# A change to a kernel

A Trainium2 kernel in raw Bass. Each change is traced through the code before it is run; then its result is given, and at the end why.

## The inputs

From the reference program:

~~~python
D_MODEL = 1024
BATCH = 1
SEQ = 256
DEPTH = 2
CTX_LEN = 256
GRID_W = 64
N_MOD = 9
D_FF = 2816
NORM_EPS = 1e-6
RWKV_HEAD = 64
D_RWKV = 3 * D_MODEL // 4
RWKV_HEADS = D_RWKV // RWKV_HEAD
DECAY_RANK = 64
ICLR_RANK = 64
GATE_RANK = 128
DECAY_SCALE = 0.606531
GN_EPS = 64e-5
D_FOURIER = D_MODEL // 4
FOURIER_GROUPS = 4
FOURIER_GROUP = D_FOURIER // FOURIER_GROUPS
D_A_IN = 3 * D_RWKV + DECAY_RANK + ICLR_RANK + GATE_RANK
D_EVEN_IN = D_A_IN + D_FOURIER
D_MIX_EVEN = D_RWKV + D_FOURIER
D_CONV = 3 * D_MODEL // 4
CONV_WIDTH = 31
POOL_WIDTHS = (2, 4, 8, 16)
D_POOL = D_MODEL // 4
POOL_GROUP = D_POOL // len(POOL_WIDTHS)
D_ODD_IN = 2 * D_CONV + D_POOL
D_MIX_ODD = D_CONV + D_POOL
HEAD_DIM = 64
ATTN_GROUPS = ((128, 1), (512, 4), (2048, 16))
N_GROUPS = len(ATTN_GROUPS)
HEADS_PER_GROUP = 6
N_ATTN_HEADS = N_GROUPS * HEADS_PER_GROUP
ATTN_WIDTH = N_ATTN_HEADS * HEAD_DIM
ATTN_OUT_WIDTH = HEADS_PER_GROUP * HEAD_DIM
NUM_BUCKETS = 32
MAX_DISTANCE = 2048
def setup_inputs(seed=0):
    out = dict(first_inputs(seed))
    for name, value in second_inputs(seed + 1).items():
        if name != "x":
            out[name + "_2"] = value
    return out
def setup_inputs(seed=0):
    import zlib
    import numpy as np
    out = dict(_drawn_inputs(seed))
    spreads = {}
    factors = {'ctx': 3.959,
     'c_ctx': 5.756,
     'e_k_k': 7.526,
     'e_gn_w': 7.342,
     'e_gn_b': 28.0,
     'o_conv_b': 8.0,
     'o_cnorm_g': 6.131,
     'o_pool_scale': 4.365,
     'rel_bias_2': 8.0,
     'b_in_2': 8.0}
    for name, (base, spread) in spreads.items():
        noise = np.random.default_rng([zlib.crc32(name.encode()), seed]).standard_normal(out[name].shape)
        drawn = base * np.exp(spread * noise) if base else spread * noise
        out[name] = __import__('jax').numpy.asarray(drawn.astype(out[name].dtype))
    for name, factor in factors.items():
        out[name] = (out[name] * factor).astype(out[name].dtype)
    return out
~~~

## The kernel

This version passes the check below. Parts that the changes do not touch are left out, as marked.

~~~python
from contextlib import ExitStack, contextmanager
import numpy as np
import concourse.bass as bass
from concourse import mybir
F32 = mybir.dt.float32
ALU = mybir.AluOpType
ACT = mybir.ActivationFunctionType
AX_X = mybir.AxisListType.X
P = 128
D = 1024
KD = D // P
SEQ = 256
DFF = 2816
KF = DFF // P
RW = 768
KR = RW // P
# ... lines 17 to 19 left out
CONVW = 31
POOLW = (2, 4, 8, 16)
LAT = SEQ // P
BOTH_TILES = range(6, 19)
HEADS = 6
GROUPS = ((128, 1), (512, 4), (2048, 16))
RET_H = 4
ALPHA = 4 ** 0.25
NEG = -1.0e30
RING = 4
SLOT = 2048
DOWN_SLOT = 11 * P
STREAM = []
ADA_TILES = 72
ADA_PAIRS = 2 * ADA_TILES // 2
ADA_RING = 8
ADA_FIRST = 8
ADA_ORDER = tuple(range(KD, 2 * KD)) + tuple(range(KD)) + tuple(range(2 * KD, 2 * ADA_TILES))
# ... lines 38 to 59 stand in the diff
    table, slot, group = {}, 0, 0
    for name, slots, per_group, cut, matrix, layer, col in STREAM:
        st = Stage()
        st.slots, st.per_group, st.cut, st.matrix, st.layer, st.col = slots, per_group, cut, matrix, layer, col
        st.first, st.group = slot, group
        table[name] = st
        slot, group = slot + slots, group + slots // per_group
    return table
ST = place_stages()
VEC = {}
# ... lines 70 to 74 left out
    VEC[_name] = (_at, _n)
    _at += _n
NVEC = _at
# ... lines 78 to 81 left out
    def step(self, name):
        engine = name.split(".")[0]
        assert name not in self.found, name
        self.count[engine] = self.count.get(engine, 0) + 1
        self.found[name] = [self.count[engine], 0]
        if engine in self.open:
            self.open[engine].append(name)
        return self.sems[engine], 1
    def past(self, name, i=0):
        if self.known is None:
            return self.sems[name.split(".")[0]], 1
        at, per = self.known[name]
        return self.sems[name.split(".")[0]], (at + per * i if per else at)
    @contextmanager
    def loop(self, eng, engine, turns):
        start = self.count.get(engine, 0)
        self.open[engine] = []
        with eng.Fori(0, turns) as i:
            yield i
        per = self.count.get(engine, 0) - start
        for name in self.open.pop(engine):
            self.found[name][1] = per
        self.count[engine] = start + per * turns
# ... lines 105 to 109 left out
        self.pos = (st.first + j) % RING
        self.turn = (st.first + j) // RING + i
        g = j // st.per_group
        self.group = st.group + g + (RING // st.per_group) * i
        self.par = (st.group + g) % 2
        self.opens = j % st.per_group == 0
        self.closes = j % st.per_group == st.per_group - 1
        self.half = j % st.per_group
        self.item = g + (RING // st.per_group) * i
def program(nc, A, known):
    S = Steps(known)
    step, past = S.step, S.past
    with ExitStack() as ctx:
        def sb(name, *shape):
            return ctx.enter_context(nc.sbuf_tensor(name, [P, *shape], F32))
        def sem(name):
            return ctx.enter_context(nc.semaphore(name))
        ring = sb("ring", RING, SLOT)
        h = sb("h", 2, KD, SEQ)
        y = sb("y", 2, KD, SEQ)
        vec = sb("vec", NVEC)
        mod = sb("mod", 2, NMOD, KD, 2)
        gain = sb("gain", 2, 3, KD, 2)
        gate = sb("gate", 2, 3, KD, 2)
        ones = sb("ones", P)
        blk = sb("blk", P)
        ident = sb("ident", P)
        rs = sb("rs", 2, SEQ)
        sg = sb("sg", 2, 2 * SEQ)
        arena_floats = 36500
        arena = sb("arena", arena_floats)
        ps = ctx.enter_context(nc.psum_tensor("ps", [P, 8, 512], F32))
        cursor = [0]
        def take(*shape):
            n = int(np.prod(shape))
            ap = arena[:, cursor[0]:cursor[0] + n]
            cursor[0] += n
            assert cursor[0] <= arena_floats, (cursor[0], shape)
            letters = "abcde"[:len(shape)]
            if len(shape) > 1:
                ap = ap.rearrange(f"p ({' '.join(letters)}) -> p {' '.join(letters)}",
                                  **dict(zip(letters[1:], shape[1:])))
            return ap
        def V(name, k=0, n=1):
            at = VEC[name][0]
            if isinstance(k, int):
                return vec[:, at + k:at + k + n]
            return vec[:, bass.ds(k + at, n)]
        for e in ("pe", "dve", "act", "pool"):
            S.sems[e] = sem(f"{e}_step")
        cond_in = sem("cond_in")
        ada_landed = [sem(f"ada{k}_landed") for k in range(ADA_RING)]
# ... lines 162 to 167 stand in the diff
        pool_in = sem("pool_params_in")
        two_in = sem("block_two_params_in")
        bias_out = sem("bias_out")
        strips_in = sem("strips_in")
        brow_in = sem("brow_in")
        out_done = sem("out_done")
        def slots(eng, engine, name, peel=False):
            st = ST[name]
            full, rest = divmod(st.slots, RING)
            begin = 0
            if peel or full == 1:
                for j in range(RING):
                    s = Slot(st, 0, j)
                    s.key = f"{name}_p{j}"
                    yield s
                begin = 1
            if full - begin > 0:
                with S.loop(eng, engine, full - begin) as i:
                    for j in range(RING):
                        s = Slot(st, i + begin, j)
                        s.i, s.key = i, f"{name}_{j}"
                        yield s
            for j in range(rest):
                s = Slot(st, full, j)
                s.i, s.key = 0, f"{name}_r{j}"
                yield s
        def slots_flat(name):
            st = ST[name]
            for j in range(st.slots):
                s = Slot(st, 0, 0)
                s.i, s.l, s.n, s.key = 0, j, st.first + j, f"{name}_u{j}"
                s.pos, s.turn = (st.first + j) % RING, (st.first + j) // RING
                g = j // st.per_group
                s.group, s.par, s.item = st.group + g, (st.group + g) % 2, g
# ... lines 202 to 207 stand in the diff
        z_f = take(2, SEQ)
        omu, hmu, omka = take(20), take(20), take(6)
        masks_at = cursor[0]
# ... lines 211 to 224 left out
        cursor[0] = big_at
# ... lines 226 to 252 left out
        cursor[0] = 0
        u_pad = take(KR, SEQ + CONVW - 1)
        u_acc = take(KR, SEQ)
        u_sq = take(KR, SEQ)
# ... lines 257 to 259 left out
        pool_at = cursor[0]
        band = take(4, 2, SEQ)
# ... lines 262 to 271 stand in the diff
        ada_products = take(2, D)
        cursor[0] = 0
# ... lines 274 to 286 left out
        cursor[0] = scratch_at
# ... lines 288 to 294 left out
        def tile_of(s, m, n=SEQ):
            return ps[:, s.par, m * SEQ:(m + 1) * SEQ] if n == SEQ else ps[:, 2 * s.par + m, 0:n]
# ... lines 297 to 321 left out
        def landed_by(name, s):
            return 16 * (s.turn + 1)
# ... lines 324 to 340 left out
        def _(pool):
# ... lines 342 to 361 left out
            for p in range(-1, UNITS):
# ... lines 363 to 368 left out
                if unit(p + 1):
                    if (p + 1) % 2 == 0 and p > 0:
                        pool.wait_ge(*past(f"pe.up{(p + 1) // 2}"))
                        pool.dma_start(ups, A["ups"][(p + 1) // 2 + 1]).then_inc(ups_in, 16)
                    elif p == -1:
                        pool.wait_ge(*past("pe.up0"))
                        pool.dma_start(ups, A["ups"][1]).then_inc(ups_in, 16)
# ... lines 376 to 378 left out
                    level_of(p + 1, 0)
                    if unit(p):
# ... lines 381 to 404 stand in the diff
            def linear(name, x, n, kts=KD, tiles=2, rows=P):
                st = ST[name]
                for s in slots(pe, "pe", name):
                    pe.wait_ge(landed[s.pos], landed_by(name, s))
                    if s.opens:
                        pe.wait_ge(psum_free, s.group + 1)
                    for m in range(tiles):
# ... lines 412 to 418 left out
                    last.then_inc(slots_used, 1)
            def linear_tok(name, x):
                for s in slots(pe, "pe", name):
# ... lines 422 to 427 left out
                    last.then_inc(slots_used, 1)
# ... lines 429 to 434 left out
            def norm(name, segs):
                sum_tiles(f"{name}_sum", [y[:, 0:segs, k, :] for k in range(KD)],
                          seg2(4)[:, 0:segs], lambda k: f"act.{name}_sq{k // 4}" if k % 4 == 0 else None)
                pe.wait_ge(*past(f"act.{name}_y"))
            def ffn(name, x, n):
                linear(name + "_gu", x, n)
# ... lines 441 to 446 stand in the diff
            pe.wait_ge(mats_in, 48)
            norm("n0", 2)
            ffn("f1_0", y2, 512)
            norm("n1", 2)
            for s in slots_flat("e_in"):
                pe.wait_ge(landed[s.pos], landed_by("e_in", s))
                pe.wait_ge(psum_free, s.group + 1)
                for m in range(2):
                    both = 2 * s.l + m in BOTH_TILES
# ... lines 456 to 459 left out
                last.then_inc(slots_used, 1)
            pe.wait_ge(psum_free, released("e_out"))
# ... lines 462 to 718 left out
            for p in range(-1, UNITS + 2):
                for lev in range(1, LEVELS):
# ... lines 721 to 725 left out
                    between(p, 2 * lev)
                if unit(p):
                    halves_x(p)
                between(p, 2 * LEVELS - 1)
                if unit(p):
                    halves_t(p)
                between(p, 2 * LEVELS)
# ... lines 733 to 746 stand in the diff
                              start=(k == 0), stop=(k == CONVW - 1))
                last.then_inc(*step(f"pe.conv{n}"))
            pe.wait_ge(pool_in, 16)
# ... lines 750 to 760 left out
            sum_tiles("cn_sum", [u_sq[:, k] for k in range(KR)], ps[:, 4, 0:SEQ],
                      lambda k: "act.cn_sq" if k == 0 else None)
            pe.wait_ge(*past("act.cn_y"))
# ... lines 764 to 770 stand in the diff
                .then_inc(*step("pe.dist"))
            for l in range(2):
                if l == 0:
                    pe.wait_ge(*past("act.n6_y"))
                linear(f"qk_a{l}", h1, SEQ)
                linear_tok(f"v_a{l}", h1)
                def half_slot(s, name, m, by_token):
                    if m == 0:
                        pe.wait_ge(landed[s.pos], landed_by(name, s))
                        pe.wait_ge(psum_free, s.group + 1)
# ... lines 781 to 884 left out
                linear(f"rp{l}", lambda k: g_r[:, k], SEQ, kts=16, tiles=1)
                pe.wait_ge(psum_free, released(f"out{l}"))
                linear(f"out{l}", y1, SEQ)
                def layer_norm(name):
                    sum_tiles(f"{name}_mean", [h[:, 0, k] for k in range(KD)], ps[:, 4, 0:SEQ], lambda k: None)
                    sum_tiles(f"{name}_var", [h[:, 0, k] for k in range(KD)], ps[:, 5, 0:SEQ],
                              lambda k: f"act.{name}_sq" if k == 0 else None)
# ... lines 892 to 899 stand in the diff
            f = nc.scalar.activation
            def norm(name, before, segs, l, idx, final=False):
                act.wait_ge(psum_free, released(before))
# ... lines 903 to 908 left out
                for k in range(KD):
                    if name == "n0":
                        act.wait_ge(*past(f"dve.ada_sum{ada_sum_of(ADA_FIRST + k)}"))
                    act.wait_ge(*past(f"dve.{name}_y{k}"))
                    if final:
                        last = f(h[:, 0, k], y[:, 0, k], ACT.Copy)
                    else:
                        for sgm in range(segs):
# ... lines 917 to 926 stand in the diff
            f(cond, cond, ACT.Silu).then_inc(*step("act.cond"))
            act.wait_ge(vec_in, 16)
            act.wait_ge(x_in, 16)
            norm("n0", "f1_0_gu", 2, 0, 0)
            for s in slots_flat("f1_0_gu"):
                act.wait_ge(slots_used, s.n + 1)
                f(sg[:, s.par], ps[:, 2 * s.par, :], ACT.Silu).then_inc(*step(f"act.{s.key}"))
            norm("n1", "e_in", 2, 0, 1)
            act.wait_ge(psum_free, released("e_out"))
# ... lines 936 to 938 left out
            for c in range(LAT):
                act.wait_ge(*past(f"pe.four_c{c}"))
                f(four[:, c].rearrange("p a b -> p (a b)"), ps[:, 4 + c, :], ACT.Copy).then_inc(*step(f"act.four_c{c}"))
            act.wait_ge(*past("pe.four_t"))
            f(y[:, 0, 6:8, :].rearrange("p a b -> p (a b)"), ps[:, 0, :], ACT.Copy).then_inc(*step("act.four_out"))
            flat = lambda ap: ap.rearrange("p h c t -> p (h c t)")
# ... lines 945 to 1039 left out
            for p in range(-1, UNITS + 2):
                for lev in range(1, LEVELS + 1):
# ... lines 1042 to 1050 left out
                    if lev == 5:
                        rhs_copy(p - 1, 3)
                        if unit(p):
# ... lines 1054 to 1062 stand in the diff
                f(sig_b[:, s.par], tile_of(s, 1), ACT.Sigmoid).then_inc(*step(f"act.{s.key}"))
            act.wait_ge(*past("pe.pool"))
            f(p_ch[0:64].rearrange("p a b -> p (a b)"), ps[0:64, 5:7, :].rearrange("p a b -> p (a b)"), ACT.Copy) \
# ... lines 1066 to 1068 left out
                .then_inc(*step("act.cn_sq"))
            act.wait_ge(*past("pe.cn_sum"))
            f(rs[:, 0], ps[:, 4, 0:SEQ], ACT.Sqrt, bias=V("eps6"), scale=1.0 / RW).then_inc(*step("act.cn_std"))
# ... lines 1072 to 1078 stand in the diff
            act.wait_ge(bias_out, 16)
            act.dma_start(strip, strips).then_inc(strips_in, 16)
            for l in range(2):
# ... lines 1082 to 1109 left out
                for i in range(HALVES + 1):
                    _, h_o, h_m, h_v, _, _ = retention_at(i)
                    if i and i % 2 == 0:
# ... lines 1113 to 1116 left out
                        else:
                            pair = gates[:, 2 * at - 16:2 * at - 14]
# ... lines 1119 to 1131 left out
                def layer_norm(name, which):
# ... lines 1133 to 1135 left out
                    f(rs[:, 0], ps[:, 5, 0:SEQ], ACT.Sqrt, bias=V("eps5"), scale=1.0 / D).then_inc(*step(f"act.{name}_std"))
                    for k in range(KD):
                        act.wait_ge(*past(f"dve.{name}_y{k}"))
                        last = f(h[:, 0, k], h[:, 0, k], ACT.Identity, bias=V("ln", (4 * l + 2 * which + 1) * KD + k))
                    last.then_inc(*step(f"act.{name}_y" if (l, which) != (1, 1) else "act.final"))
# ... lines 1141 to 1147 stand in the diff
            tt, ts, stt = nc.vector.tensor_tensor, nc.vector.tensor_scalar, nc.vector.scalar_tensor_tensor
            links = [0]
# ... lines 1150 to 1154 left out
            def norm(name, segs, gains):
                v.wait_ge(*past(f"act.{name}_std"))
                nc.vector.reciprocal(rs[:, 0:segs], rs[:, 0:segs]).then_inc(*step(f"dve.{name}_rstd"))
                v.wait_ge(*past(f"dve.{name}_rstd"))
                for k in range(KD):
# ... lines 1160 to 1171 stand in the diff
                        continue
                    v.wait_ge(slots_used, s.n + 1)
                    for m in range(tiles):
                        k = tiles * s.item + m
                        for sgm in range(segs):
                            at = (3 * l + which) * 2 * KD
                            hv = h[:, sgm, bass.ds(k, 1), :].rearrange("p a b -> p (a b)")
                            assert segs == 1
# ... lines 1180 to 1185 stand in the diff
            nc.vector.memset(rs[:], 0.0).then_inc(psum_free, 2)
            nc.vector.memset(mod[:], 0.0).then_inc(*step("dve.mod_zero"))
# ... lines 1188 to 1190 left out
            def adaln(count):
                for n in range(ada_at[0], min(ada_at[0] + count, 2 * ADA_TILES)):
                    l, col = divmod(ADA_ORDER[n], ADA_TILES)
# ... lines 1194 to 1445 left out
            for p in range(-1, UNITS + 2):
# ... lines 1447 to 1473 left out
                minus_u(before, 3)
                fill(p, 11)
                if own:
                    joined(p)
                chunk_out(before, 3)
# ... lines 1479 to 1490 stand in the diff
            for s in slots(v, "dve", "o_in"):
                v.wait_ge(*past(f"act.{s.key}", s.i))
                tt(u_pad[:, bass.ds(s.l, 1), 15:15 + SEQ].rearrange("p a b -> p (a b)"), tile_of(s, 0),
                   sig_b[:, s.par], ALU.mult).then_inc(psum_free, 1)
            for s in slots(v, "dve", "o_q"):
                v.wait_ge(slots_used, s.n + 1)
                nc.vector.tensor_copy(q_tok, tiles_of(s)).then_inc(psum_free, 1)
            v.wait_ge(psum_free, released("o_out"))
# ... lines 1499 to 1518 left out
            v.wait_ge(*past("dve.cn_rstd"))
            for k in range(KR):
# ... lines 1521 to 1529 stand in the diff
            def biased(name, dst, at):
                for s in slots(v, "dve", name):
                    v.wait_ge(slots_used, s.n + 1)
                    for m in range(2):
                        last = ts(dst[:, bass.ds(2 * s.l + m, 1), :], tiles_of(s)[:, m:m + 1],
                                  V("b_in", at + m + 2 * s.l), None, ALU.add)
                    last.then_inc(psum_free, 1)
            def biased_tok(name, dst, at):
                for s in slots(v, "dve", name):
                    v.wait_ge(slots_used, s.n + 1)
                    row = brow[:, bass.ds(at + 256 * s.l, 256)]
                    tt(dst[:, :, bass.ds(256 * s.l, 256)], tiles_of(s),
                       row.unsqueeze(1).to_broadcast([P, 2, 256]), ALU.add).then_inc(psum_free, 1)
            for l in range(2):
# ... lines 1544 to 1547 left out
                def score(n):
# ... lines 1549 to 1551 left out
                    src = ps[:, 2:4, :].rearrange("p a (g t) -> p (a g) t", t=SEQ)[:, 0:3, 0:width]
# ... lines 1553 to 1647 left out
                def add_scaled(name, tiles):
                    for s in slots(v, "dve", name):
                        if not s.closes:
                            continue
                        v.wait_ge(slots_used, s.n + 1)
                        hv = h[:, 0, bass.ds(tiles * s.item, tiles), :]
                        stt(hv, hv, ALPHA, tiles_of(s)[:, 0:tiles], ALU.mult, ALU.add) \
                            .then_inc(psum_free, 1)
                def layer_norm(name, which):
                    v.wait_ge(*past(f"pe.{name}_mean"))
                    stt(y[:, 0], ps[:, 4, 0:SEQ].unsqueeze(1).to_broadcast([P, KD, SEQ]), -1.0 / D, h[:, 0],
                        ALU.mult, ALU.add).then_inc(*step(f"dve.{name}_cen"))
# ... lines 1660 to 1662 left out
                    for k in range(KD):
                        stt(h[:, 0, k], y[:, 0, k], V("ln", (4 * l + 2 * which) * KD + k), rs[:, 0], ALU.mult, ALU.mult) \
# ... lines 1665 to 1675 stand in the diff
def _trace(nc, shapes, known):
    A = {k: nc.dram_tensor(f"in_{k}", s, F32, kind="ExternalInput").ap() for k, s in shapes.items()}
    A["out"] = nc.dram_tensor("out_0", (P, KD, SEQ), F32, kind="ExternalOutput").ap()
    A["scratch"] = nc.dram_tensor("dist_scratch", (18, P, 512), F32, kind="Internal").ap()
    return {name: tuple(at) for name, at in program(nc, A, known).found.items()}
def _constants():
# ... lines 1682 to 1692 left out
    pair = np.stack([np.stack([s < t, s <= t]), np.stack([s > t, s >= t])]).astype(float)
    reset = np.broadcast_to((np.arange(P) > 0).astype(float), (P, 4, P))
    own = np.concatenate([levels[:, :, 0:64, 0:64], levels[:, :, 64:, 64:]], 2)
    out["masks"] = np.concatenate([own.transpose(2, 0, 1, 3).reshape(P, -1), pair.transpose(2, 0, 1, 3).reshape(P, -1),
                                   reset.reshape(P, -1), np.tile(np.eye(64), (2, 1))], 1).astype(f)
# ... lines 1698 to 1702 left out
    half = P
# ... lines 1704 to 1726 left out
def _layout(x):
    f = np.float32
    tiles = lambda a: np.ascontiguousarray(np.asarray(a, f).reshape(-1, P).T)
    twice = lambda a: np.repeat(tiles(a), 2, 1)
    b_feat, b_rows = [], []
    for l in range(2):
        b = np.asarray(x["b_in_2"][l], f)
        at = np.cumsum([0, 1152, 1152, 1152, 1024, 1024, 2048, 2048, 1024, 1024])
# ... lines 1735 to 1738 left out
    cols = np.asarray(x["ada_w"], f).transpose(0, 2, 1).reshape(2 * ADA_TILES, P, D)[list(ADA_ORDER)]
    arrays["ada_t"] = cols.reshape(ADA_PAIRS, 2, P, D).transpose(0, 2, 1, 3)
    arrays["cond"] = np.concatenate([np.asarray(x["c"][0], f), np.asarray(x["c_ctx"], f)])[None]
    for name, n_slots, per_group, cut, matrix, layer, col in STREAM:
        w = np.asarray(x[matrix][layer], f)
        w = w.reshape(-1, P, w.shape[1])
        if cut == "cols" and name[:3] == "v_a":
            w = np.concatenate([w[:, :, col:col + 1152], np.zeros((KD, P, P), f)], 2)
            laid = w.reshape(KD, P, n_slots, 256).transpose(2, 1, 0, 3)
        elif cut == "cols":
            laid = w[:, :, col:col + 256 * n_slots].reshape(KD, P, n_slots, 256).transpose(2, 1, 0, 3)
        elif cut == "pair":
            other = w[:, :, col:] if isinstance(col, int) else np.asarray(x[col][layer], f).reshape(KD, P, -1)
            two = np.stack([a[:, :, 0:P * n_slots].reshape(KD, P, n_slots, P) for a in (w, other)])
# ... lines 1753 to 1758 stand in the diff
            laid = w.reshape(3, P, n_slots, 256).transpose(2, 1, 0, 3)
        arrays[f"w_{name}"] = laid.reshape(n_slots, P, SLOT_USED[cut])
    vec = np.zeros((P, NVEC), f)
    def put(name, a):
        at, n = VEC[name]
        vec[:, at:at + n] = a
# ... lines 1765 to 1774 left out
    put("ln", np.concatenate([tiles(x[n + "_2"][l]) for l in range(2) for n in ("ln1_g", "ln1_b", "ln2_g", "ln2_b")], 1))
# ... lines 1776 to 1779 left out
    both = np.stack([np.asarray(x["x"][0], f), np.asarray(x["ctx"][0], f)])
# ... lines 1781 to 1783 left out
        cols = slice(t * P, (t + 1) * P)
# ... lines 1785 to 1801 left out
    inputs = {k: np.asarray(v) for k, v in inputs.items()}
# ... lines 1803 to 1805 left out
    for _ in range(2):
# ... lines 1807 to 1811 left out
~~~

## The check

Each version is built for the chip and then run in the instruction-level simulator with its race detector on. The run must end, and the outputs must be finite and agree with the reference within bounds. A version can fail by a data race, a semaphore race, a deadlock, NaN or inf, wrong values, a read of memory that it has not written, or a refusal by the build. The simulator fills memory that was never written with NaN and refuses most reads of bytes that still belong to an earlier tile. The race detector takes semaphore waits and drains, with what follows from them, as order. Queue order serves between TensorE's matmuls and transposes, except in the row-tile case below; on another engine it does not order a compute instruction's write after an earlier compute instruction's read, whatever the distance. It also counts as data races, when nothing orders them, two engines on one PSUM bank and 32-partition quadrant, reads included; two matmuls from different row tiles of one tiling mode into one bank and quadrant; and two Pool instructions in which different Q7 cores both read or both write the same 16 partitions, the cores being counted from each operand's start partition. A wait on an engine's compute instruction covers its earlier compute instructions. Most reads of SBUF or PSUM bytes last written under another tensor's name are refused, padding included.

## Change 1, to the kernel above

~~~diff
--- before.py
+++ after.py
@@ -38,22 +38,26 @@
 ADA_GU, ADA_DOWN = 3, 4
 def _ffn(name, gate_up, up, down, l):
     return [(name + "_gu", 22, 1, "pair", gate_up, l, up), (name + "_down", 16, 2, "down", down, l, 0)]
+def _seven(name, gate_up, up, down, l):
+    return [(name + "_gu", 22, 1, "quarters", gate_up, l, up), (name + "_down", 12, 3, "quarters_down", down, l, 0)]
+SEVEN = ("f2_0", "f1_1", "f2_1", "fx_0", "fx_1")
 STREAM += _ffn("f1_0", "ffn1_w_gu", DFF, "ffn1_w_down", 0)
 STREAM += [("e_in", 11, 1, "cols", "e_w_in", 0, 0), ("e_out", 4, 1, "cols", "e_w_out", 0, 0)]
-STREAM += _ffn("f2_0", "ffn2_w_gu", DFF, "ffn2_w_down", 0) + _ffn("f1_1", "ffn1_w_gu", DFF, "ffn1_w_down", 1)
+STREAM += _seven("f2_0", "ffn2_w_gu", DFF, "ffn2_w_down", 0) + _seven("f1_1", "ffn1_w_gu", DFF, "ffn1_w_down", 1)
 STREAM += [("o_in", 6, 1, "pair", "o_w_in", 0, RW), ("o_q", 1, 1, "cols", "o_w_in", 0, 2 * RW),
            ("o_out", 4, 1, "cols", "o_w_out", 0, 0)]
-STREAM += _ffn("f2_1", "ffn2_w_gu", DFF, "ffn2_w_down", 1)
+STREAM += _seven("f2_1", "ffn2_w_gu", DFF, "ffn2_w_down", 1)
 for _l in range(2):
     STREAM += [(f"qk_a{_l}", 9, 1, "cols", "w_in_2", _l, 0), (f"v_a{_l}", 5, 1, "cols", "w_in_2", _l, 2304),
                (f"qk_r{_l}", 8, 1, "cols", "w_in_2", _l, 3456), (f"v_r{_l}", 8, 1, "cols", "w_in_2", _l, 5504),
                (f"g_r{_l}", 8, 1, "cols", "w_in_2", _l, 7552), (f"gate{_l}", 8, 1, "cols", "w_in_2", _l, 9600),
                (f"ap{_l}", 4, 1, "flat", "w_attn_proj_2", _l, 0), (f"rp{_l}", 8, 1, "tall", "w_ret_proj_2", _l, 0),
                (f"out{_l}", 4, 1, "cols", "w_out_2", _l, 0)]
-    STREAM += _ffn(f"fx_{_l}", "w_ffn_gate_2", "w_ffn_up_2", "w_ffn_down_2", _l)
+    STREAM += _seven(f"fx_{_l}", "w_ffn_gate_2", "w_ffn_up_2", "w_ffn_down_2", _l)
 WEIGHTS = ("ffn1_w_gu", "ffn1_w_down", "ffn2_w_gu", "ffn2_w_down", "e_w_in", "e_w_out", "o_w_in", "o_w_out",
            "w_in_2", "w_attn_proj_2", "w_ret_proj_2", "w_out_2", "w_ffn_gate_2", "w_ffn_up_2", "w_ffn_down_2")
-SLOT_USED = {"cols": SLOT, "pair": SLOT, "down": DOWN_SLOT, "tall": SLOT, "flat": 3 * 256}
+SLOT_USED = {"cols": SLOT, "pair": SLOT, "down": DOWN_SLOT, "tall": SLOT, "flat": 3 * 256, "quarters": SLOT,
+             "quarters_down": SLOT}
 class Stage:
     pass
 def place_stages():
@@ -162,6 +166,7 @@
         landed = [sem(f"slot{k}_landed") for k in range(RING)]
         slots_used = sem("slots_used")
         psum_free = sem("psum_free")
+        pool_summed, dve_summed = sem("pool_weights_summed"), sem("dve_weights_summed")
         vec_in, x_in, mats_in = sem("vec_in"), sem("x_in"), sem("mats_in")
         even_in = sem("even_params_in")
         ups_in = sem("ups_in")
@@ -202,6 +207,16 @@
                 s.opens, s.half = j % st.per_group == 0, j % st.per_group
                 s.closes = s.half == st.per_group - 1
                 yield s
+        def hidden_tile(l):
+            return l // 2 + 11 * (l % 2)
+        def pairs_of(s, name):
+            return (4, 0) if name.endswith("_gu") else (min(4, 11 - 4 * s.half), 4 * s.half)
+        def quarter(s, i, n=4):
+            return ring[:, s.pos, 512 * i:512 * i + n * P]
+        def summed_at(s, name):
+            return 34 * SEVEN.index(name.rsplit("_", 1)[0]) + (22 if name.endswith("_down") else 0) + s.l + 1
+        def seven_slots(name):
+            return [(s, name + part) for part in ("_gu", "_down") for s in slots_flat(name + part)]
         def released(name):
             return ST[name].group + 2
         z_a = take(20, 2 * SEQ)
@@ -262,10 +277,15 @@
         pool_w = take(4, P)
         pool_params = arena[:, pool_at:cursor[0]]
         CONV_PE = KR // 2
-        cursor[0] = KF * 512
+        cursor[0] = arena_floats - CONV_PE * CONVW * P
         taps = take(CONV_PE * CONVW, P)
         hid = arena[:, 0:KF * 512].rearrange("p (k s t) -> p k s t", k=KF, s=2)
         hid1 = arena[:, 0:KF * SEQ].rearrange("p (k s t) -> p k s t", k=KF, s=1)
+        cursor[0] = KF * SEQ
+        hid_sums = take(4, KF // 2, P)
+        in_sums = take(4, 4, P)
+        w_sums = take(RING, 4, 512)
+        quads = take(2, 8, P)
         cursor[0] = KF * 512
         ada_ring = take(ADA_RING, 2, D)
         cond = take(2, D)
@@ -381,24 +401,41 @@
                         pool.wait_ge(*past(f"pe.x{p}_{LEVELS - 1}"))
                     level_of(p + 1, 1)
             pool.wait_ge(ups_in, 16 * (KR + 1))
-            pool.wait_ge(psum_free, released("f1_1_gu"))
+            def weight_sums(name):
+                for s, stage in seven_slots(name):
+                    n = pairs_of(s, stage)[0]
+                    both, less, rest = (w_sums[:, s.pos, i, 0:n * P] for i in (0, 1, 3))
+                    pool.wait_ge(landed[s.pos], landed_by(stage, s))
+                    nc.gpsimd.tensor_tensor(both, quarter(s, 2, n), quarter(s, 3, n), ALU.add) \
+                        .then_inc(*step(f"pool.both_{s.key}"))
+                    pool.wait_ge(*past(f"pool.both_{s.key}"))
+                    nc.gpsimd.tensor_tensor(less, both, quarter(s, 0, n), ALU.subtract) \
+                        .then_inc(*step(f"pool.less_{s.key}"))
+                    pool.wait_ge(*past(f"pool.less_{s.key}"))
+                    nc.gpsimd.tensor_tensor(rest, quarter(s, 1, n), less, ALU.subtract).then_inc(pool_summed, 1)
+            pool.wait_ge(*past(f"dve.mixed{KR - 1}"))
+            at = VEC["conv_w"][0] + (KR - CONV_PE) * CONVW
+            with S.loop(pool, "pool", CONV_PE * CONVW // 3) as i:
+                nc.gpsimd.tensor_tensor(taps[:, bass.ds(3 * i, 3)], ident[:].unsqueeze(1).to_broadcast([P, 3, P]),
+                                        vec[:, bass.ds(3 * i + at, 3)].unsqueeze(2).to_broadcast([P, 3, P]), ALU.mult) \
+                    .then_inc(*step("pool.tap"))
+            weight_sums("f2_0")
+            weight_sums("f1_1")
+            pool.wait_ge(psum_free, released("o_in"))
+            pool.dma_start(pool_params, A["pool_params"]).then_inc(pool_in, 16)
+            pool.wait_ge(psum_free, released("f2_1_gu"))
             pool.dma_start(rope, A["rope"]).then_inc(two_in, 16)
             pool.dma_start(decay, A["decay"]).then_inc(two_in, 16)
             pool.dma_start(sc_sb[0:32, 0, 0:512], A["onehot"]).then_inc(two_in, 16)
             pool.dma_start(sc_sb[0:32, 0, 512:530], A["rel_bias"]).then_inc(two_in, 16)
             pool.dma_start(sc_sb[0:18, 1, 0:512], A["distmask"]).then_inc(two_in, 16)
-            at = VEC["conv_w"][0] + (KR - CONV_PE) * CONVW
-            nc.gpsimd.tensor_tensor(taps[:, 0], ident[:], vec[:, at:at + 1].to_broadcast([P, P]), ALU.mult)
-            with S.loop(pool, "pool", CONV_PE * CONVW - 1) as i:
-                nc.gpsimd.tensor_tensor(taps[:, bass.ds(i + 1, 1)].rearrange("p a b -> p (a b)"), ident[:],
-                                        vec[:, bass.ds(i + (at + 1), 1)].to_broadcast([P, P]), ALU.mult) \
-                    .then_inc(*step("pool.tap"))
-            pool.wait_ge(psum_free, released("o_in"))
-            pool.dma_start(pool_params, A["pool_params"]).then_inc(pool_in, 16)
+            weight_sums("f2_1")
             for l in range(2):
                 if l:
                     pool.wait_ge(psum_free, released("g_r0"))
                 pool.dma_start(brow, A["brow"][l:l + 1, :].to_broadcast([P, 3328])).then_inc(brow_in, 16)
+                pool.wait_ge(psum_free, released(f"out{l}"))
+                weight_sums(f"fx_{l}")
         @block.tensor
         def _(pe):
             mm = nc.tensor.matmul
@@ -441,6 +478,40 @@
                 pe.wait_ge(psum_free, released(name + "_down"))
                 hx = (lambda k: hid[:, k]) if n == 512 else (lambda k: hid1[:, k, 0])
                 linear(name + "_down", hx, n, kts=11, tiles=1)
+            REGION = {1: 0, 2: 1, 6: 2, 7: 3, 4: 4, 5: 5, 3: 6}
+            def seven(name, src):
+                for s, stage in seven_slots(name):
+                    down = stage.endswith("_down")
+                    pairs, base = pairs_of(s, stage)
+                    tile = (lambda k: hid1[:, k, 0]) if down else src
+                    far = KF // 2 if down else 4
+                    sums = hid_sums if down else in_sums
+                    early, late = slice(0, P), slice(P, SEQ)
+                    weights = {1: quarter(s, 0), 2: quarter(s, 1), 4: quarter(s, 3), 5: w_sums[:, s.pos, 0],
+                               6: w_sums[:, s.pos, 1], 7: w_sums[:, s.pos, 2], 3: w_sums[:, s.pos, 3]}
+                    inputs = {1: lambda j: tile(j)[:, early], 2: lambda j: tile(far + j)[:, early],
+                              3: lambda j: tile(far + j)[:, late], 5: lambda j: sums[:, 0, j], 6: lambda j: sums[:, 1, j],
+                              7: lambda j: sums[:, 2, j], 4: lambda j: sums[:, 3, j]}
+                    pe.wait_ge(landed[s.pos], landed_by(stage, s))
+                    if s.opens:
+                        pe.wait_ge(psum_free, s.group + 1)
+                    if down and s.group == ST[stage].group:
+                        pe.wait_ge(*past(f"dve.{name}_hid{base + pairs - 1}"))
+                    for number in (1, 2, 5, 7, 6, 3, 4):
+                        if number == 5:
+                            pe.wait_ge(pool_summed, summed_at(s, stage))
+                            pe.wait_ge(dve_summed, summed_at(s, stage))
+                        if not down and s.l == 0 and number > 3:
+                            pe.wait_ge(*past(f"dve.{name}_in{number}"))
+                        at = REGION[number]
+                        out = ps[:, 2 * s.par + at // 4, at % 4 * P:(at % 4 + 1) * P]
+                        for j in range(pairs):
+                            last = mm(out, weights[number][:, j * P:(j + 1) * P], inputs[number](base + j),
+                                      start=(s.opens and j == 0 and number in (1, 5)), stop=(s.closes and j == pairs - 1),
+                                      skip_group_check=True)
+                        if down and s.closes and number == 6:
+                            last.then_inc(*step(f"pe.{s.key}_{number}"))
+                    last.then_inc(slots_used, 1)
             y2 = lambda k: y[:, :, k, :]
             y1 = lambda k: y[:, 0, k, :]
             h1 = lambda k: h[:, 0, k, :]
@@ -733,14 +804,14 @@
             pe.wait_ge(*past(f"dve.mixed{KR - 1}"))
             linear("e_out", y1, SEQ)
             norm("n2", 1)
-            ffn("f2_0", y1, SEQ)
+            seven("f2_0", y1)
             norm("n3", 1)
-            ffn("f1_1", y1, SEQ)
+            seven("f1_1", y1)
             norm("n4", 1)
             linear("o_in", y1, SEQ)
             linear_tok("o_q", y1)
             pe.wait_ge(psum_free, released("o_out"))
-            pe.wait_ge(*past("pool.tap", CONV_PE * CONVW - 2))
+            pe.wait_ge(*past("pool.tap", CONV_PE * CONVW // 3 - 1))
             for n in range(CONV_PE):
                 for k in range(CONVW):
                     last = mm(ps[:, CONV_BANKS[n], 0:SEQ], taps[:, n * CONVW + k], u_pad[:, KR - CONV_PE + n, k:k + SEQ],
@@ -764,7 +835,7 @@
             pe.wait_ge(*past("dve.pool_y"))
             linear("o_out", y1, SEQ)
             norm("n5", 1)
-            ffn("f2_1", y1, SEQ)
+            seven("f2_1", y1)
             norm("n6", 1)
             pe.wait_ge(two_in, 80)
             mm(ps[0:18, 5, :], sc_sb[0:32, 0, 512:530], sc_sb[0:32, 0, 0:512], start=True, stop=True) \
@@ -892,8 +963,8 @@
                     pe.wait_ge(*past(f"act.{name}_y"))
                 pe.wait_ge(psum_free, released(f"fx_{l}_gu"))
                 layer_norm(f"ln{l}0")
-                ffn(f"fx_{l}", h1, SEQ)
-                pe.wait_ge(psum_free, ST[f"fx_{l}_down"].group + 8 + 2)
+                seven(f"fx_{l}", h1)
+                pe.wait_ge(psum_free, ST[f"fx_{l}_down"].group + 4 + 2)
                 layer_norm(f"ln{l}1")
         @block.scalar
         def _(act):
@@ -917,10 +988,19 @@
                             last = f(y[:, sgm, k], y[:, sgm, k], ACT.Identity,
                                      bias=mod[:, l, 3 * idx, k, sgm:sgm + 1])
                 last.then_inc(*step(f"act.{name}_y"))
-            def gate_up(name, n):
-                for s in slots(act, "act", name + "_gu"):
-                    act.wait_ge(slots_used, s.n + 1)
-                    f(sg[:, s.par, 0:n], tile_of(s, 0, n), ACT.Silu).then_inc(*step(f"act.{s.key}"))
+            def seven(name):
+                for s, stage in seven_slots(name):
+                    if stage.endswith("_gu"):
+                        act.wait_ge(slots_used, s.n + 1)
+                    elif s.closes:
+                        act.wait_ge(*past(f"pe.{s.key}_6"))
+                    else:
+                        continue
+                    f(quads[:, s.par, 7], ps[:, 2 * s.par, 0:P], ACT.Copy).then_inc(*step(f"act.{s.key}_one"))
+                    if stage.endswith("_gu"):
+                        act.wait_ge(*past(f"dve.{s.key}_gate"))
+                        f(sg[:, s.par, 0:SEQ], quads[:, s.par, 2:4].rearrange("p a t -> p (a t)"), ACT.Silu) \
+                            .then_inc(*step(f"act.{s.key}"))
             for n, mat in enumerate((ones, blk, ident)):
                 act.dma_start(mat[:], A["mats"][n]).then_inc(mats_in, 16)
             act.wait_ge(cond_in, 16)
@@ -1054,9 +1134,9 @@
                             own_blocks(p)
                     fill(p, 2 * lev)
             norm("n2", "f2_0_gu", 1, 0, 2)
-            gate_up("f2_0", SEQ)
+            seven("f2_0")
             norm("n3", "f1_1_gu", 1, 1, 0)
-            gate_up("f1_1", SEQ)
+            seven("f1_1")
             norm("n4", "o_in", 1, 1, 1)
             for s in slots(act, "act", "o_in"):
                 act.wait_ge(slots_used, s.n + 1)
@@ -1072,7 +1152,7 @@
             act.wait_ge(*past("dve.cn_y"))
             f(y[:, 0, 0:KR, :], u_acc, ACT.Silu).then_inc(*step("act.cn_y"))
             norm("n5", "f2_1_gu", 1, 1, 2)
-            gate_up("f2_1", SEQ)
+            seven("f2_1")
             norm("n6", "qk_a0", 1, 0, 0, final=True)
             act.wait_ge(*past("dve.dist_bias"))
             act.dma_start(A["scratch"], dist_bias[0:18].unsqueeze(1).to_broadcast([18, P, 512])).then_inc(bias_out, 16)
@@ -1141,7 +1221,7 @@
                     if (l, which) == (1, 1):
                         f(rs[:, 1, 0:1], V("eps5"), ACT.Copy).then_inc(*step(f"act.{name}_y"))
                 layer_norm(f"ln{l}0", 0)
-                gate_up(f"fx_{l}", SEQ)
+                seven(f"fx_{l}")
                 layer_norm(f"ln{l}1", 1)
         @block.vector
         def _(v):
@@ -1160,12 +1240,88 @@
                     for sgm in range(segs):
                         last = stt(y[:, sgm, k], h[:, sgm, k], gains(k, sgm), rs[:, sgm], ALU.mult, ALU.mult)
                     last.then_inc(*step(f"dve.{name}_y{k}"))
-            def gate_up(name, n):
-                hx = hid if n == 512 else hid1
-                for s in slots(v, "dve", name + "_gu"):
-                    v.wait_ge(*past(f"act.{s.key}", s.i))
-                    out = hx[:, bass.ds(s.l, 1)].rearrange("p k s t -> p (k s t)")
-                    tt(out, sg[:, s.par, 0:n], tile_of(s, 1, n), ALU.mult).then_inc(psum_free, 1)
+            def own_sum(s, stage):
+                n = pairs_of(s, stage)[0]
+                v.wait_ge(landed[s.pos], landed_by(stage, s))
+                tt(w_sums[:, s.pos, 2, 0:n * P], quarter(s, 0, n), quarter(s, 2, n), ALU.subtract).then_inc(dve_summed, 1)
+            def first_own_sums(name):
+                for s, stage in seven_slots(name)[0:2]:
+                    own_sum(s, stage)
+            def input_sums(name, src):
+                first, second = src[:, 0:4], src[:, 4:8]
+                v.wait_ge(*past(f"act.{name[1]}_y"))
+                tt(in_sums[:, 0], first[:, :, P:], first[:, :, 0:P], ALU.subtract).then_inc(*step(f"dve.{name[0]}_in5"))
+                tt(in_sums[:, 2], second[:, :, P:], first[:, :, P:], ALU.subtract).then_inc(*step(f"dve.{name[0]}_in7"))
+                v.wait_ge(*past(f"dve.{name[0]}_in5"))
+                tt(in_sums[:, 1], second[:, :, P:], in_sums[:, 0], ALU.subtract).then_inc(*step(f"dve.{name[0]}_in6"))
+                v.wait_ge(*past(f"dve.{name[0]}_in6"))
+                tt(in_sums[:, 3], second[:, :, 0:P], in_sums[:, 1], ALU.subtract).then_inc(*step(f"dve.{name[0]}_in4"))
+            def joined_tiles(s, used, closing, between=()):
+                banks = ps[:, 2 * s.par:2 * s.par + 2, :].rearrange("p a b -> p (a b)").rearrange("p (a t) -> p a t", t=P)
+                quad = quads[:, s.par]
+                extra = list(between) + [lambda: None] * (3 - len(between))
+                v.wait_ge(*past(f"act.{s.key}_one"))
+                tt(quad[:, 2:5:2], quad[:, 7:8].to_broadcast([P, 2, P]), banks[:, 1:3], ALU.add) \
+                    .then_inc(*step(f"dve.{s.key}_one"))
+                extra[0]()
+                v.wait_ge(*past(f"dve.{s.key}_one"))
+                tt(quad[:, 5], quad[:, 4], banks[:, 3], ALU.add).then_inc(*step(f"dve.{s.key}_two"))
+                v.wait_ge(*used)
+                tt(quad[:, 6], quad[:, 4], banks[:, 5], ALU.add).then_inc(*step(f"dve.{s.key}_three"))
+                extra[1]()
+                v.wait_ge(*past(f"dve.{s.key}_three"))
+                tt(quad[:, 3], quad[:, 6], banks[:, 6], ALU.add).then_inc(*step(f"dve.{s.key}_gate"))
+                v.wait_ge(*past(f"dve.{s.key}_two"))
+                tt(quad[:, 0:2], quad[:, 5:6].to_broadcast([P, 2, P]), banks[:, 4:6], ALU.add).then_inc(*closing)
+                extra[2]()
+            def seven(name, src, normed, finish):
+                input_sums((name, normed), src)
+                todo = seven_slots(name)
+                gu = [s for s, stage in todo if stage.endswith("_gu")]
+                def hidden(s):
+                    v.wait_ge(*past(f"act.{s.key}"))
+                    v.wait_ge(psum_free, s.group + 3)
+                    tt(hid1[:, hidden_tile(s.l), 0], sg[:, s.par, 0:SEQ], quads[:, s.par, 0:2].rearrange("p a t -> p (a t)"),
+                       ALU.mult).then_inc(*step(f"dve.{s.key}_hid"))
+                def pair_sums(s, n):
+                    j = s.l // 2
+                    near, far = hid1[:, j, 0], hid1[:, j + 11, 0]
+                    if n == 0:
+                        v.wait_ge(*past(f"dve.{s.key}_hid"))
+                        tt(hid_sums[:, 0, j], near[:, P:], near[:, 0:P], ALU.subtract)
+                        tt(hid_sums[:, 2, j], far[:, P:], near[:, P:], ALU.subtract).then_inc(*step(f"dve.{name}_hid_a{j}"))
+                    elif n == 1:
+                        v.wait_ge(*past(f"dve.{name}_hid_a{j}"))
+                        tt(hid_sums[:, 1, j], far[:, P:], hid_sums[:, 0, j], ALU.subtract) \
+                            .then_inc(*step(f"dve.{name}_hid_b{j}"))
+                    else:
+                        v.wait_ge(*past(f"dve.{name}_hid_b{j}"))
+                        tt(hid_sums[:, 3, j], far[:, 0:P], hid_sums[:, 1, j], ALU.subtract).then_inc(*step(f"dve.{name}_hid{j}"))
+                for n, (s, stage) in enumerate(todo):
+                    ahead = todo[n + 2] if n + 2 < len(todo) else None
+                    if s in gu:
+                        before = gu[s.l - 1] if s.l else None
+                        ends_pair = before is not None and before.l % 2 == 1
+                        def first(before=before, ends_pair=ends_pair, ahead=ahead):
+                            own_sum(*ahead)
+                            if before is not None:
+                                hidden(before)
+                            if ends_pair:
+                                pair_sums(before, 0)
+                        rest = [(lambda part=part, before=before: pair_sums(before, part)) for part in (1, 2)] if ends_pair else []
+                        joined_tiles(s, (slots_used, s.n + 1), (psum_free, 1), [first] + rest)
+                        if s is gu[-1]:
+                            hidden(s)
+                            for part in range(3):
+                                pair_sums(s, part)
+                        continue
+                    if ahead is not None:
+                        own_sum(*ahead)
+                    if s.closes:
+                        joined_tiles(s, (slots_used, s.n + 1), step(f"dve.{s.key}_second"))
+                        v.wait_ge(*past(f"dve.{s.key}_second"))
+                        v.wait_ge(*past(f"dve.{s.key}_gate"))
+                        finish(s.item, quads[:, s.par, 0:4].rearrange("p (m a) t -> p m (a t)", m=2))
             def add_gated(name, segs, l, which, tiles):
                 for s in slots(v, "dve", name):
                     if not s.closes:
@@ -1180,6 +1336,16 @@
                             last = stt(hv, tile_of(s, m),
                                        gate_f[:, bass.ds(at + 2 * k + sgm, 1)], hv, ALU.mult, ALU.add)
                     last.then_inc(psum_free, 1)
+            def gated(l, which):
+                def finish(item, tiles):
+                    for m in (0, 1):
+                        k = 2 * item + m
+                        last = stt(h[:, 0, k], tiles[:, m], gate[:, l, which, k, 0:1], h[:, 0, k], ALU.mult, ALU.add)
+                    last.then_inc(psum_free, 1)
+                return finish
+            def scaled_sum(item, tiles):
+                hv = h[:, 0, 2 * item:2 * item + 2, :]
+                stt(hv, hv, ALPHA, tiles, ALU.mult, ALU.add).then_inc(psum_free, 1)
             gate_f = gate[:].rearrange("p a b c d -> p (a b c d)")
             mod_f = mod[:].rearrange("p a b c d -> p (a b c d)")
             v.wait_ge(vec_in, 16)
@@ -1479,12 +1645,13 @@
                 fill(p, 12)
             v.wait_ge(*past(f"dve.mixed{KR - 1}"))
             add_gated("e_out", 1, 0, 1, 2)
+            v.wait_ge(ups_in, 16 * (KR + 1))
+            first_own_sums("f2_0")
             norm("n2", 1, gains(0, 2))
-            gate_up("f2_0", SEQ)
-            add_gated("f2_0_down", 1, 0, 2, 1)
+            seven("f2_0", y[:, 0], "n2", gated(0, 2))
+            first_own_sums("f1_1")
             norm("n3", 1, gains(1, 0))
-            gate_up("f1_1", SEQ)
-            add_gated("f1_1_down", 1, 1, 0, 1)
+            seven("f1_1", y[:, 0], "n3", gated(1, 0))
             nc.vector.memset(u_pad[:, :, 0:15], 0.0)
             nc.vector.memset(u_pad[:, :, 15 + SEQ:], 0.0)
             norm("n4", 1, gains(1, 1))
@@ -1521,9 +1688,9 @@
                 last = stt(u_acc[:, k], u_acc[:, k], V("cnorm_g", k), rs[:, 0], ALU.mult, ALU.mult)
             last.then_inc(*step("dve.cn_y"))
             add_gated("o_out", 1, 1, 1, 2)
+            first_own_sums("f2_1")
             norm("n5", 1, gains(1, 2))
-            gate_up("f2_1", SEQ)
-            add_gated("f2_1_down", 1, 1, 2, 1)
+            seven("f2_1", y[:, 0], "n5", gated(1, 2))
             norm("n6", 1, lambda k, sgm: V("final_g", k))
             v.wait_ge(*past("pe.dist"))
             tt(dist_bias[0:18], ps[0:18, 5, :], sc_sb[0:18, 1, 0:512], ALU.add).then_inc(*step("dve.dist_bias"))
@@ -1665,11 +1832,10 @@
                             .then_inc(*step(f"dve.{name}_y{k}"))
                 add_scaled(f"out{l}", 2)
                 v.wait_ge(psum_free, released(f"fx_{l}_gu"))
+                first_own_sums(f"fx_{l}")
                 layer_norm(f"ln{l}0", 0)
-                gate_up(f"fx_{l}", SEQ)
-                v.wait_ge(*past(f"act.ln{l}0_y"))
-                add_scaled(f"fx_{l}_down", 1)
-                v.wait_ge(psum_free, ST[f"fx_{l}_down"].group + 8 + 2)
+                seven(f"fx_{l}", h[:, 0], f"ln{l}0", scaled_sum)
+                v.wait_ge(psum_free, ST[f"fx_{l}_down"].group + 4 + 2)
                 layer_norm(f"ln{l}1", 1)
     return S
 _OUT = (D, SEQ)
@@ -1753,6 +1919,14 @@
             laid = two.transpose(3, 2, 1, 0, 4)
         elif cut == "down":
             laid = w.reshape(2, 11, P, KD, P).transpose(3, 0, 2, 1, 4)
+        elif cut == "quarters":
+            other = w[:, :, col:] if isinstance(col, int) else np.asarray(x[col][layer], f).reshape(KD, P, -1)
+            two = np.stack([a[:, :, 0:P * n_slots].reshape(2, 4, P, n_slots, P) for a in (w, other)])
+            laid = two[:, :, :, :, [i // 2 + 11 * (i % 2) for i in range(n_slots)]].transpose(4, 3, 0, 1, 2, 5)
+        elif cut == "quarters_down":
+            two = np.zeros((2, 12, P, D // 256, 2, P), f)
+            two[:, 0:11] = w.reshape(2, 11, P, D // 256, 2, P)
+            laid = two.reshape(2, 3, 4, P, D // 256, 2, P)[:, :, :, :, :, ::-1].transpose(4, 1, 3, 5, 0, 2, 6)
         elif cut == "tall":
             laid = w.reshape(16, P, KD, P).transpose(2, 1, 0, 3)
         else:
~~~

### Trace

1. Hunks in order.
- Stages: `_seven` gives 22 gate/up slots and 12 down slots in groups of 3 for five FFNs.
- Semaphores: `pool_summed`, `dve_summed`.
- Helpers: `hidden_tile`, `pairs_of`, `quarter`, `summed_at`, `seven_slots`.
- Arena: taps go to its end; `hid_sums`, `in_sums`, `w_sums`, `quads` are new.
- Pool: `weight_sums`, taps three per trip, later DMAs of rope and the rest.
- PE: `seven`, seven products into two PSUM banks; `group + 4 + 2`.
- ACT: `seven`, copy of product 1, then Silu.
- DVE: own sums, input sums, `joined_tiles`, pair sums, `gated`, `scaled_sum`.
- Host layouts: `quarters`, `quarters_down`.

2. Algebra. With A11..A22 = quarters 0..3, Pool makes S1 = q2+q3, S2 = S1-q0, S4 = q1-S2, and DVE makes S3 = q0-q2. Inputs: T1 = B12-B11, T2 = B22-T1, T3 = B22-B12, and B21-T2. Regions 0..6 hold P1, P2, P6, P7, P4, P5, P3. Then quad 2 = P1+P2, quad 4 = P1+P6, quad 5 = quad 4+P7, quad 6 = quad 4+P5, quad 3 = quad 6+P3, quads 0 and 1 = quad 5+P4 and quad 5+P5. These are the four blocks with the right signs. The down layout reverses the two output tiles, so quads 0:2 are tile 0, as `finish` expects.

3. Arena. hid1 ends at 5632, `hid_sums` at 11264, `in_sums` at 13312, `w_sums` at 21504, `quads` at 23552. Taps take 3·31·128 = 11904 floats from 24596 to 36500. These do not overlap. The places of rope, brow and strip are left out.

4. PSUM flags. Do two starts harm each other? Product 1 starts bank 2·par; 2, 7 and 6 follow in it without start at other columns. Product 5 starts bank 2·par+1; 3 and 4 follow. The Trainium skill's PSUM page says that clear bits make such a matmul overwrite, so each first write replaces and the later slots of a group add. Closed.

5. Weight sums. Could a reused `w_sums` slot be overwritten early? Pool and DVE wait on `landed[s.pos]`, and PE increments `slots_used` only after waiting on both sum semaphores. `summed_at` gives 1 for f2_0 gu slot 0, 22 for the last gu slot, 23 for down slot 0, 34 for the last, and 35 for the first f1_1 slot. The producers' counts agree. The loader lines are left out.

6. Gate/up on DVE, slot 0: ACT waits `slots_used` and copies P1; DVE waits for that and runs `_one`, `_two`, `_three`, `_gate`, each stepping `dve_step` by 1, and closes on `(psum_free, 1)`. ACT then waits `_gate` and runs Silu. In slot 1, `hidden` for slot 0 waits `psum_free` at group+3, exactly the count after slot 0's closing. Middle slot 10: `hidden(9)` and the first two parts of `pair_sums` run between its joins, the third part after the last of them. Slot 21: `hidden(20)` inside, then `hidden(21)` and its sums afterwards, giving `hid10`. Does anything wait on a later instruction of its own queue? In this path every `step` call sits on the instruction that carries it, so number and issue order agree.

7. Down slots on PE: slot 0 uses pairs 0..3, slot 1 pairs 4..7, slot 2 pairs 8..10, and waits on `dve.f2_0_hid3`, `hid7`, `hid10`. At slot 2 product 6 steps `pe.{key}_6`, ACT copies P1, and products 3 and 4 go to the other bank. Those waits are met after step 6.

8. Down slot 2 on DVE, the first with `s.closes`: `joined_tiles(s, (slots_used, s.n + 1), step(f"dve.{s.key}_second"))`. When is that `step` counted? Python evaluates the argument before the body of `joined_tiles`. `step` does `self.count[engine] = self.count.get(engine, 0) + 1` and stores that number at once. With c steps already numbered, `_second` is c+1, `_one` c+2, `_two` c+3, `_three` c+4, `_gate` c+5. The instruction carrying `_second` is, however, issued last, through `.then_inc(*closing)`.

9. Following the semaphore: `dve_step` stands at c once all earlier DVE instructions finish. `_one` completes and makes it c+1. Next on the same queue is `v.wait_ge(*past(f"dve.{s.key}_one"))`, with value c+2. `extra[0]` is an empty lambda here, since the down call passes no `between`. Can another increment supply the missing one? `own_sum` uses `dve_summed`, and releases use `psum_free`; `dve_step` rises only from numbered DVE steps, of which the next, `_two`, is issued behind this wait. The first pass of `known` is only numbering, and the second replays the same order, so it keeps the mismatch. DVE stays here.

10. Does the rest drain? The group's `psum_free` comes from `finish`, behind the wait. PE can still fill the next down group in the other banks, but needs further `dve_summed` increments, and the norm after f2_0 never starts. ACT, Pool and the loader end up waiting as well, so the output DMA is never reached.

11. Remaining places, briefly. Taps: 31 trips, and PE waits on trip 30, which agrees with `past`. `scaled_sum` loses its wait on the layer norm, but `input_sums` waits `act.ln{l}0_y`. The twelve down slots make 4 groups, so `group + 4 + 2` is right.

12. Weighing: arithmetic, PSUM flags and slot counts hold, and the unseen placement of the second block's buffers would matter only later. The early-numbered `_second` makes DVE wait for its own later increment at the first closing down slot of f2_0, on every schedule. The forecast is a hang there.

Verdict before the run: it deadlocks (chance of passing: 3 in 100).

### Result

The version deadlocked.

~~~text
DeadlockException: Deadlock detected!
simulate(): machine quiescent with 68 timeline(s) still parked — deadlock:
  core 0 I-17389: parked on SemWait { wait: SyncWait { sync_type: semaphore, id: 100, ant_name: Some("pe_step"), wait_mode: sem_ge_imm, wait_value: Some(494), wait_reg: None }, receive_overhead_ns: 8 }
  core 0 I-1890: parked on SemWait { wait: SyncWait { sync_type: semaphore, id: 113, ant_name: Some("slot0_landed"), wait_mode: sem_ge_imm, wait_value: Some(352), wait_reg: None }, receive_overhead_ns: 35 }
[cut]
~~~

## Trying a fix

Step 8 found it. The uncut lines agree: `slot0_landed` at 352 is turn 21, slot 84, down slot 9 of `f2_0`, which needs slot 80 used; `dve_summed` covers only slot 79. `pe_step` at 494 is likely product 6 of slot 80. The closing number must be taken at issue.

~~~diff
--- before.py
+++ after.py
@@ -1273,5 +1273,5 @@
                 tt(quad[:, 3], quad[:, 6], banks[:, 6], ALU.add).then_inc(*step(f"dve.{s.key}_gate"))
                 v.wait_ge(*past(f"dve.{s.key}_two"))
-                tt(quad[:, 0:2], quad[:, 5:6].to_broadcast([P, 2, P]), banks[:, 4:6], ALU.add).then_inc(*closing)
+                tt(quad[:, 0:2], quad[:, 5:6].to_broadcast([P, 2, P]), banks[:, 4:6], ALU.add).then_inc(*closing())
                 extra[2]()
             def seven(name, src, normed, finish):
@@ -1310,5 +1310,5 @@
                                 pair_sums(before, 0)
                         rest = [(lambda part=part, before=before: pair_sums(before, part)) for part in (1, 2)] if ends_pair else []
-                        joined_tiles(s, (slots_used, s.n + 1), (psum_free, 1), [first] + rest)
+                        joined_tiles(s, (slots_used, s.n + 1), lambda: (psum_free, 1), [first] + rest)
                         if s is gu[-1]:
                             hidden(s)
@@ -1319,5 +1319,5 @@
                         own_sum(*ahead)
                     if s.closes:
-                        joined_tiles(s, (slots_used, s.n + 1), step(f"dve.{s.key}_second"))
+                        joined_tiles(s, (slots_used, s.n + 1), lambda: step(f"dve.{s.key}_second"))
                         v.wait_ge(*past(f"dve.{s.key}_second"))
                         v.wait_ge(*past(f"dve.{s.key}_gate"))
~~~

With `closing()` called at the last addition, `_one` to `_gate` are numbered before `_second`, so each wait asks for an increment already issued. Both callers pass a callable, and the number of increments is unchanged. The remaining risk lies in what the hang hid: the arena places of the second block's buffers against `w_sums` and `quads`, and the earlier taps, whose neighbours are not printed. The printed waits and counts hold, so a pass is likelier than not. Chance of passing: 77 in 100.

The patched version passed the check.

The two printed timelines do not show DVE's own wait on `dve_step`; they fit it, and the patch changes only the numbering. The pass confirms that renumbering ends the deadlock; it does not show the chip's behaviour, as the patched version was not run there. The patch cures the fault: it adds no wait or increment and gives up nothing of the change. The only other caller passes `(psum_free, 1)`, which numbers nothing, so no second place needs mending. That slot 84 "needs slot 80 used" rests on the loader's left-out lines and was not marked as likely.

## Why change 1 failed

The deciding rule comes from the code: `step` gives a number when it is called, and numbers must follow issue order. Before the change the down stages closed with an increment of `psum_free`, which takes no number, and no printed line passed a `step` result into a helper. A chip would hang too, since an unsatisfiable semaphore wait is one of the causes of hangs in the Trainium skill's hang page; not run.

The trace in hindsight. Steps 8 and 9 decided it, by the right cause. Step 6 confined its claim that number and issue order agree to the gate/up path, and that holds. Step 10 says rightly that PE "needs further `dve_summed` increments", but "PE can still fill the next down group in the other banks" is false for the whole group: DVE issues `own_sum(*ahead)` two slots ahead, so when it stops at down slot 2 it has issued sums through slot 4. Slot 5, which closes the next group, lacks its `dve_summed` increment, so PE gets through slots 3 and 4 and the first two products of slot 5 only. The outcome is unaffected. Step 5 left the loader, and step 3 the places of rope, brow and strip, on left-out lines; the patched version's pass settles both for the simulator.

To carry over. When a helper that numbers semaphore steps at call time is passed as an argument, check that its number is taken where its instruction is issued and not before the steps inside the callee.
